# A change to a kernel

A Trainium2 kernel in raw Bass. Each change is traced through the code before it is run; then its result is given, and at the end why.

## The inputs

From the reference program:

~~~python
D_MODEL = 1024
BATCH = 1
SEQ = 256
DEPTH = 1
DEC_BATCH = 8
DEC_SEQ = 1
PAST_LEN = 2048
PAGE_SIZE = 128
D_CONV = D_MODEL
CONV_W = 3
N_RET_HEADS = 4
RET_DK = D_MODEL // N_RET_HEADS
RET_DV = 2 * RET_DK
RET_QK = N_RET_HEADS * RET_DK
RET_VDIM = N_RET_HEADS * RET_DV
RET_CHUNK = 128
ROPE_BASE = 10000.0
N_EXPERTS = 32
TOP_K = 4
D_FF = D_MODEL
SWIGLU_ALPHA = 1.702
SWIGLU_LIMIT = 7.0
EXPERT_BLOCK = 128
NORM_EPS = 1e-5
SPLIT_WIDTHS = (D_CONV, D_CONV, D_CONV, RET_QK, RET_QK, RET_VDIM, RET_VDIM, D_MODEL, D_MODEL)
N_IN_COLS = sum(SPLIT_WIDTHS)
kernel_name = "hybrid_conv_retention_moe_step"
_drawn_inputs = setup_inputs
def setup_inputs(seed: int = 0) -> dict:
    key = jax.random.key(seed)
    ks = jax.random.split(key, 20)
    f32 = jnp.float32
    nrm = lambda k, s, sc: jax.random.normal(k, s, f32) * sc
    return {
        "x_prompt": nrm(ks[0], (BATCH, SEQ, D_MODEL), 1.0),
        "x_sample": nrm(ks[1], (DEC_BATCH, DEC_SEQ, D_MODEL), 1.0),
        "state_conv": nrm(ks[2], (DEPTH, DEC_BATCH, CONV_W - 1, D_CONV), 0.5),
        "state_ret": nrm(ks[3], (DEPTH, DEC_BATCH, N_RET_HEADS, RET_DK, RET_DV), 0.1),
        "norm1": 1.0 + nrm(ks[4], (DEPTH, D_MODEL), 0.02),
        "w_in": nrm(ks[5], (DEPTH, D_MODEL, N_IN_COLS), D_MODEL ** -0.5),
        "conv_w": nrm(ks[6], (DEPTH, CONV_W, D_CONV), CONV_W ** -0.5),
        "w_a": nrm(ks[7], (DEPTH, D_CONV, D_MODEL), D_CONV ** -0.5),
        "w_b": nrm(ks[8], (DEPTH, RET_VDIM, D_MODEL), RET_VDIM ** -0.5),
        "w_o": nrm(ks[9], (DEPTH, D_MODEL, D_MODEL), D_MODEL ** -0.5),
        "norm2": 1.0 + nrm(ks[10], (DEPTH, D_MODEL), 0.02),
        "w_router": nrm(ks[11], (DEPTH, D_MODEL, N_EXPERTS), D_MODEL ** -0.5),
        "b_router": nrm(ks[12], (DEPTH, N_EXPERTS), 0.01),
        "w_e1": nrm(ks[13], (DEPTH, N_EXPERTS, D_MODEL, 2 * D_FF), D_MODEL ** -0.5),
        "b_e1": nrm(ks[14], (DEPTH, N_EXPERTS, 2 * D_FF), 0.02),
        "w_e2": nrm(ks[15], (DEPTH, N_EXPERTS, D_FF, D_MODEL), D_FF ** -0.5),
        "b_e2": nrm(ks[16], (DEPTH, N_EXPERTS, D_MODEL), 0.02),
        "norm_f": 1.0 + nrm(ks[17], (D_MODEL,), 0.02),
    }
def setup_inputs(seed=0):
    import zlib
    import numpy as np
    out = dict(_drawn_inputs(seed))
    spreads = {}
    factors = {'b_router': 2.813, 'b_e1': 5.501, 'b_e2': 6.277, 'norm_f': 2.87}
    for name, (base, spread) in spreads.items():
        noise = np.random.default_rng([zlib.crc32(name.encode()), seed]).standard_normal(out[name].shape)
        drawn = base * np.exp(spread * noise) if base else spread * noise
        out[name] = __import__('jax').numpy.asarray(drawn.astype(out[name].dtype))
    for name, factor in factors.items():
        out[name] = (out[name] * factor).astype(out[name].dtype)
    return out
~~~

## The kernel

This version passes the check below. Parts that the changes do not touch are left out, as marked.

~~~python
import concourse.bass as bass
from concourse import mybir
from contextlib import ExitStack
import numpy as np
F32 = mybir.dt.float32
BF16 = mybir.dt.bfloat16
I32 = mybir.dt.int32
ALU = mybir.AluOpType
ACT = mybir.ActivationFunctionType
AX = mybir.AxisListType
D = 1024
LP = 256
NS = 8
T = LP + NS
TT = 3
ROWS = (128, 128, NS)
KD = D // 128
H = 4
DK = D // H
DV = 2 * DK
NV = DV // 128
PAST = 2048
E = 32
TOP = 4
SLOTS = 64
PAIRS = E // 2
MAX_ROUNDS = -(-T // SLOTS)
# ... lines 28 to 34 left out
Y_BANKS = (4, 2)
ADD_TILES = ((0, 0), (0, 1), (1, 0), (1, 1))
TILE_ORDER = (2, 0, 1)
SPLITS = ((0, 2, 0, D), (0, 0, 0, D), (1, 2, 0, D), (1, 0, 0, D),
          (0, 1, 0, D // 2), (0, 1, D // 2, D), (1, 1, 0, D // 2), (1, 1, D // 2, D))
RANKED = 4096.0
RING = 12
CH = 2048
MIXER_CHUNKS = 5 * RING
W1_CHUNKS = 4
W2_CHUNKS = W1_CHUNKS // 2
# ... lines 46 to 53 stand in the diff
C_KDEC = C_TRI + 128
C_SLOT = C_KDEC + 2 * H
C_THR = C_SLOT + SLOTS
C_PICK = C_THR + MAX_ROUNDS
C_COS = C_PICK + E + 2
C_SIN, C_COSK, C_SINK = C_COS + T, C_COS + 2 * T, C_COS + 3 * T
C_MASK = C_COS + 4 * T
N_CONST = C_MASK + H * LP
# ... lines 62 to 87 left out
    for part in range(3):
        c[32 * part:32 * part + E, C_PICK:C_PICK + E + 2] = np.eye(E)[:, np.arange(E + 2) % E]
    return c
def mixer_parts():
# ... lines 92 to 104 left out
    yield from columns("w_in", 0, W_GA + 512, ("proj", ("ga", 1), 3))
    for n, w, c in (("wa", "w_a", 0), ("gb", "w_in", W_GB)):
        for g in range(2):
            yield from columns(w, 0, c + 512 * g, ("proj", (n, g), 3))
    for g in range(2):
        for half in range(2):
# ... lines 111 to 116 stand in the diff
    return np.ascontiguousarray(np.stack(parts)).reshape(MIXER_CHUNKS, 128, CH)
def laid_out_experts(inputs):
    w1 = np.asarray(inputs["w_e1"][0]).reshape(PAIRS, 2 * W1_CHUNKS, W1_KS, 128, 2 * D).transpose(0, 1, 3, 2, 4)
    w2 = np.asarray(inputs["w_e2"][0]).reshape(PAIRS, 2 * W2_CHUNKS, W2_FS, 128, D).transpose(0, 1, 3, 2, 4)
    out = np.empty((PAIRS, PAIR_CHUNKS, 128, WIDE), np.float32)
# ... lines 122 to 124 left out
def laid_out_tail(inputs):
    p = np.arange(128)
    same_row = (p[:, None] % 32 == p[None, :] % 32).astype(np.float32)
# ... lines 128 to 130 left out
DEFERRED = (2, 3)
# ... lines 132 to 134 left out
def mixer_order():
    main = []
    def proj(name, work=3.6):
# ... lines 138 to 153 left out
    order, due, held, summed, ends = [], [], [], [], []
    now, last, n = 0.0, 0.0, 0
    values_at = {}
    for event, work in main:
# ... lines 158 to 175 left out
        if n < H * NS and n // NS in values_at and now - values_at[n // NS] > VALUES_TO_STEP \
# ... lines 177 to 180 left out
            last = now
# ... lines 182 to 187 left out
    at = {e: i for i, e in enumerate(order)}
# ... lines 189 to 209 left out
        elif what in ("rsT", "kt"):
            use(event, TURN_BANK)
        elif what in ("sc", "ss"):
            use(event, SUM_BANK)
        elif what in ("out", "st"):
# ... lines 215 to 233 left out
def build(nc, a, o):
    order = mixer_order()
    plan, uses = bank_plan(order)
    ctx = ExitStack()
    with ctx:
        def sb(name, shape, dt=F32):
            return ctx.enter_context(nc.sbuf_tensor(name, shape, dt))
        def sem(name):
            return ctx.enter_context(nc.semaphore(name))
        ring = sb("ring", [128, RING, CH])
        hx = sb("hx", [128, TT, D])
        cst = sb("cst", [128, N_CONST])
# ... lines 246 to 254 left out
        arena = sb("arena", [128, 21700])
        def view(at, *dims):
            n = int(np.prod(dims))
            assert at + n <= 21700
            v = arena[:, at:at + n]
            if len(dims) == 2:
                v = v.rearrange("p (a b) -> p a b", a=dims[0])
            if len(dims) == 3:
                v = v.rearrange("p (a b c) -> p a b c", a=dims[0], b=dims[1])
            return v
# ... lines 265 to 285 left out
        S = [view(17480 + 1024 * n, 2, DV) for n in range(3)]
        vb = [view(20552 + 512 * n, DV) for n in range(2)]
# ... lines 288 to 290 left out
        aT = view(11880, KD, T)
        ctok = view(14000, D)
# ... lines 293 to 337 stand in the diff
        ident = cst[:, C_ID:C_ID + 128]
        tri = cst[:, C_TRI:C_TRI + 128]
        slot_no = cst[:, C_SLOT:C_SLOT + SLOTS]
        def mask(h, n):
            return cst[:, C_MASK + h * LP:C_MASK + h * LP + n]
        v_kept_dram = nc.dram_tensor("v_kept", (len(DEFERRED), 128, 2, DV), F32, kind="Internal").ap()
# ... lines 344 to 349 stand in the diff
        emptied = [sem(f"emptied{n}") for n in range(8)]
        x_in = [sem(f"x_in{t}") for t in range(TT)]
# ... lines 352 to 359 left out
        gate_sig, st_out = sem("gate_sig"), sem("st_out")
# ... lines 361 to 364 left out
        S_scaled, S_new, S_read = sem("S_scaled"), sem("S_new"), sem("S_read")
        rq_half, rq_ready, rq_used = sem("rq_half"), sem("rq_ready"), sem("rq_used")
# ... lines 367 to 372 stand in the diff
        part_ready, rest_ready, parts_zero = sem("part_ready"), sem("rest_ready"), sem("parts_zero")
        h_decode, xps_ready = sem("h_decode"), sem("xps_ready")
# ... lines 375 to 380 left out
        up_done, g_clip, u_clip, sig_ready, ug_ready, act_ready = (sem("up_done"), sem("g_clip"), sem("u_clip"),
# ... lines 382 to 385 left out
        hs_zero, hs_ready, tail_in, pad_zero = sem("hs_zero"), sem("hs_ready"), sem("tail_in"), sem("pad_zero")
# ... lines 387 to 407 left out
        def was_filled(eng, name):
            bank, n = plan[name]
            eng.wait_ge(filled[bank], n)
# ... lines 411 to 414 left out
        def _(sp):
            sp.dma_start(hx[0:NS, 2, :], a["x_sample"][:, 0, :]).then_inc(x_in[2], 16)
            for t in range(2):
                sp.dma_start(hx[:, t, :], a["x_prompt"][0, 128 * t:128 * (t + 1), :]).then_inc(x_in[t], 16)
            def load_tables(n):
                c = slice(TABLE_PARTS[n], TABLE_PARTS[n + 1])
                sp.dma_start(cst[:, c], a["tables"][:, c]).then_inc(cst_in[n], 16)
            load_tables(0)
            sp.dma_start(prow[R_STATE:R_STATE + 2 * NS, :], a["state_conv"][0].rearrange("b w d -> (b w) d")).then_inc(prow_in, 16)
            sp.dma_start(prow[R_CONV:R_CONV + 3, :], a["conv_w"][0]).then_inc(prow_in, 16)
            sp.dma_start(prow[R_NORM:R_NORM + 1, :], a["norm1"]).then_inc(prow_in, 16)
            sp.dma_start(prow[R_NORM2:R_NORM2 + 1, :], a["norm2"]).then_inc(prow_in, 16)
            mixer = [last for *_, last in mixer_parts()]
            assert len(mixer) == MIXER_CHUNKS
            def slot_free(n):
                was_filled(sp, mixer[n])
            for n in range(MIXER_CHUNKS):
                if n >= RING:
                    slot_free(n - RING)
                sp.dma_start(ring[:, n % RING, :], w_mixer[n]).then_inc(chunk[n % RING], 16)
                if n in (1, 3):
                    load_tables(1 + n // 2)
            def used(it, n):
                if n < 2 * W1_CHUNKS:
                    e, part = divmod(n, W1_CHUNKS)
                    if part == W1_CHUNKS - 1:
                        sp.wait_ge(up_done, 2 * it + (e + 1))
                    else:
                        sp.wait_ge(chunk_used, COUNTED * it + ((W1_CHUNKS - 1) * e + part + 1))
                else:
                    e, part = divmod(n - 2 * W1_CHUNKS, W2_CHUNKS)
                    if part == W2_CHUNKS - 1:
# ... lines 447 to 481 stand in the diff
            sp.wait_ge(y_scaled, 1)
            sp.dma_start(o["y_prompt"][0, 0:128, :], hx[:, 0, :]).then_inc(y_out, 16)
            sp.wait_ge(y_scaled, 2)
            sp.dma_start(o["y_prompt"][0, 128:256, 0:512], hx[:, 1, 0:512]).then_inc(y_out, 16)
            sp.wait_ge(y_out, 16 * 7)
        @block.gpsimd
        def _(pool):
# ... lines 489 to 497 left out
            src = a["state_ret"][0]
            total = H * NS
            def load(n):
# ... lines 501 to 504 left out
                pool.dma_start(S[n % 3], src[b, h].rearrange("(k p) v -> p k v", p=128)).then_inc(S_in[n % 3], 16)
            def load_v(n):
# ... lines 507 to 511 left out
                pool.dma_start(vb[n % 2], v_dram[h, b:b + 1, :].to_broadcast([128, DV])).then_inc(vb_in[n % 2], 16)
            pool.wait_ge(xn_ready, TT)
            pool.dma_start(router[:, :, :], a["w_router"][0].rearrange("(k p) e -> p k e", p=128)).then_inc(router_in, 16)
            pool.dma_start(router_b[:, :], a["b_router"].to_broadcast([128, E])).then_inc(router_in, 16)
# ... lines 516 to 520 left out
            for n in range(total):
# ... lines 522 to 525 left out
                if n + 2 < total:
                    load_v(n + 2)
                if 3 <= n + 2 < total:
# ... lines 529 to 541 stand in the diff
                pool.dma_start(v_kept[i], v_kept_dram[i]).then_inc(kept_in, 16)
                pool.dma_start(k_kept[i], k_kept_dram[i]).then_inc(kept_in, 16)
            pool.wait_ge(merged_ready, KD)
            pool.tensor_copy(pick[:, :, :], cst[:, C_PICK:C_PICK + 2].rearrange("p (e o) -> p e o", o=1)
                             .to_broadcast([128, 2, SLOTS])).then_inc(pick_ready, 1)
            pool.memset(xps[:, :], 0.0).then_inc(parts_zero, 1)
            def rest(i):
                part, t, lo, hi = SPLITS[i]
                n = ROWS[t]
                pool.wait_ge(part_ready, i + 1)
                is_part = xp[:, t, part, lo:hi] if t < 2 else sample_part[0:n, part, :]
                if part == 0:
                    src, dst = xn2[t][0:n, lo:hi], xn2[t][0:n, lo:hi]
                else:
                    src, dst = xn2[t][0:n, lo:hi], xp[:, t, 2, lo:hi] if t < 2 else sample_part[0:n, 2, :]
                    pool.wait_ge(rest_ready, SPLITS.index((0, t, lo, hi)) + 1)
# ... lines 558 to 565 stand in the diff
            pool.wait_ge(rounds_ready, 1)
            rounds = pool.value_load(rounds_i[0:1, 0:1], min_val=1, max_val=MAX_ROUNDS)
            pool.wait_ge(routed, 1)
            with pool.Fori(0, rounds) as r:
                with pool.Fori(0, PAIRS) as pair:
# ... lines 571 to 575 left out
                    pool.tensor_copy(pick[:, :, :],
                                     cst[:, bass.ds(e + C_PICK, 2)].rearrange("p (e o) -> p e o", o=1)
                                     .to_broadcast([128, 2, SLOTS])).then_inc(pick_ready, 1)
                pool.wait_ge(cols_ready, PAIRS * (r + 1))
                pool.tensor_tensor(rg[:, 0, :, :], rg[:, 0, :, :],
                                   cst[:, C_THR + 1:C_THR + 2].rearrange("p (a o) -> p a o", a=1).to_broadcast([128, TT, E + 2]),
# ... lines 582 to 587 stand in the diff
            for primed in (xg_lo,):
                ac.sem_inc(primed, PRIMED)
# ... lines 590 to 602 left out
            for event in order:
# ... lines 604 to 622 left out
                if what == "v":
                    t = which[1]
                    bank = read(ac, event)
                    if t < 2:
                        if t == 0 and h >= 1:
                            if h - 1 in DEFERRED:
                                was_filled(ac, ("out", h - 1, 1))
                                ac.wait_ge(saved, 32 * (DEFERRED.index(h - 1) + 1))
# ... lines 631 to 660 left out
                elif what == "st":
                    for g in range(2):
                        use = ("st", h, g)
                        bank = read(ac, use)
                        if g == 0 and h >= 1:
                            ac.wait_ge(st_out, 16 * h)
# ... lines 667 to 669 left out
                    ac.dma_start(o["ret_prompt"][0, 0, h].rearrange("(k p) v -> p k v", p=128), st[:, :, :]).then_inc(st_out, 16)
# ... lines 671 to 682 left out
                elif what == "ct":
                    bank = read(ac, event)
                    if h == 0:
                        ac.wait_ge(st_out, 16 * (H - len(DEFERRED)))
# ... lines 687 to 692 left out
                elif what == "proj":
# ... lines 694 to 704 left out
                    elif name in ("ga", "gb"):
                        bank = read(ac, event)
                        if name == "ga" and j == 0:
                            ac.wait_ge(rT_ready, H - 1 + g)
                        if (name, g, j) == ("gb", 0, 0):
                            was_filled(ac, ("proj", ("wa", 1), 3))
                        dst = (gas if name == "ga" else gbs)[:, 4 * g + j, :]
                        empties(ac.activation(dst, bank[:, 0:T], ACT.Sigmoid), event)
            def norm2(t):
                n = ROWS[t]
                ac.activation(squares2[t][0:n, :], hx[0:n, t, :], ACT.Square, accum_out=stat[0:n, t:t + 1]).then_inc(sumsq2, 1)
                ac.wait_ge(mean2, TILE_ORDER.index(t) + 1)
                ac.activation(stat[:, 6 + t:7 + t], stat[:, 3 + t:4 + t], ACT.Sqrt).then_inc(root2, 1)
            def split(part, t, lo=0, hi=D):
# ... lines 719 to 723 left out
                dst = xp[:, t, part, lo:hi] if t < 2 else sample_part[0:n, part, :]
                ac.activation(dst, xn2[t][0:n, lo:hi], ACT.Copy).then_inc(part_ready, 1)
# ... lines 726 to 744 left out
            for part in range(3):
                ac.activation(xps[32 * part:32 * part + NS, :], sample_part[0:NS, part, :], ACT.Copy).then_inc(xps_ready, 1)
            ac.wait_ge(hs_zero, 1)
            for j in range(4):
# ... lines 749 to 754 stand in the diff
            def low_half(g):
                ac.wait_ge(gathered, 2 * g + (1 + PRIMED))
# ... lines 757 to 763 stand in the diff
            state_half(0, 1)
            state_out(0)
            low_half(0)
            ac.wait_ge(below_max, 1)
            ac.activation(route[:, 3:6, :], route[:, 3:6, :], ACT.Exp).then_inc(gate_exp, 1)
# ... lines 769 to 774 left out
            rounds = ac.value_load(rounds_i[0:1, 0:1], min_val=1, max_val=MAX_ROUNDS)
            with ac.Fori(0, rounds) as r:
                with ac.Fori(0, PAIRS) as pair:
                    it = r * PAIRS + pair
                    ac.wait_ge(pg_turned, it + (1 + PRIMED))
                    ac.wait_ge(pad_zero, 1)
# ... lines 781 to 787 stand in the diff
                        ac.wait_ge(act_turned, 2 * it + e + 1)
                        ac.activation(actT[:, e, :], psum[TURN_BANKS[e]][:, :], ACT.Copy).then_inc(actT_ready, 1)
                    for e in range(2):
                        ac.wait_ge(down_done, 2 * it + e + 1)
                        ac.activation(ysb[SLOTS * e:SLOTS * (e + 1), 512:1024], psum[Y_BANKS[e]][64:128, :], ACT.Copy)\
                            .then_inc(y_hi_ready, 1)
            ac.activation(stat[:, 13:14], stat[:, 12:13], ACT.Sqrt)
            ac.wait_ge(added, ADDS * PAIRS * rounds + 1)
            ac.activation(squares3[:, 4, 0:256], hs[:, :], ACT.Square, accum_out=stat[:, 4:5]).then_inc(hs_squared, 1)
            for n, (t, c) in enumerate(ADD_TILES):
                ac.wait_ge(added, ADDS * PAIRS * rounds + (n + 2))
# ... lines 799 to 808 left out
                if n == 1:
                    ac.wait_ge(hs_summed, 1)
                    ac.activation(stat[:, 7:8], psum[3][:, 0:1], ACT.Sqrt, scale=1.0 / D, bias=stat[:, 15:16]).then_inc(hs_root, 1)
            ac.wait_ge(inv3, 2)
            ac.wait_ge(gained, 1)
            ac.activation(y_gained, y_gained, ACT.Copy, scale=stat[:, 11:12]).then_inc(y_last, 1)
# ... lines 815 to 821 stand in the diff
            for primed in (P_ready, xg_hi):
                v.sem_inc(primed, PRIMED)
# ... lines 824 to 828 left out
                v.wait_ge(dve, steps[0])
            def prepare_experts():
# ... lines 831 to 837 stand in the diff
                    own(v.memset(parts[3 * E:128, :], 0.0))
                    src = bias[0:E, :]
                    for part in range(3):
                        own(v.tensor_copy(bias_part[0:E, 0:n], src))
# ... lines 842 to 846 left out
                        src = bias_rest[0:E, 0:n]
                v.sem_inc(prepared, 1)
            def mean_to(src, dst, out_sem):
                v.tensor_scalar(dst, src, 1.0 / D, EPS, ALU.mult, ALU.add).then_inc(out_sem, 1)
# ... lines 851 to 869 left out
            v.tensor_copy(xsT[:, :, 0:NS], xnT[:, :, LP:T]).then_inc(xsT_ready, 1)
# ... lines 871 to 873 left out
            def rotate(event):
                _, (name, g), j = event
                dst, cs, sn = (qT, cos, sin) if name == "q" else (kT, cosk, sink)
# ... lines 877 to 885 left out
                v.tensor_tensor(dst[:, j - 1, :], rot[:, 0, :], rot[:, 1, :], ALU.subtract).then_inc(qk_ready, 1)
                v.tensor_tensor(dst[:, j, :], rot[:, 2, :], rot[:, 3, :], ALU.add).then_inc(qk_ready, 1)
# ... lines 888 to 1024 left out
            def logits(t):
# ... lines 1026 to 1045 left out
            for t in TILE_ORDER:
# ... lines 1047 to 1055 left out
                            turned(1, 0)
                else:
# ... lines 1058 to 1064 stand in the diff
                    own(logits(2))
                    empties(logits(0), "logits")
                    was_read(v, "logits")
# ... lines 1068 to 1074 left out
                    empties(v.tensor_tensor(hx[:, 1, 512:1024], hx[:, 1, 512:1024], bank[:, :], ALU.add), ("wo", 1, 1))
# ... lines 1076 to 1100 left out
            hot(P[:, 0:2, :], 0).then_inc(first_hot, 1)
            hot(P32, 1).then_inc(first_hot, 1)
# ... lines 1103 to 1109 left out
            hot(P[:, 4:6, :], 2).then_inc(P_ready, 1)
# ... lines 1111 to 1119 left out
            def high_half(g):
                v.wait_ge(gathered, 2 * g + (2 + PRIMED))
                v.tensor_copy(xgT[:, 4:8, :], psum[7][:, :].rearrange("p (k s) -> p k s", k=4)).then_inc(xg_hi, 1)
# ... lines 1123 to 1144 left out
            rounds = v.value_load(rounds_i[0:1, 0:1], min_val=1, max_val=MAX_ROUNDS)
            slots = slot_no.rearrange("p (o s) -> p o s", o=1).to_broadcast([128, 2 * TT, SLOTS])
            def per_slot(n):
                return rgc[:, n, :, :].rearrange("p t (e o) -> p (t e) o", o=1).to_broadcast([128, 2 * TT, SLOTS])
            def one_hots(g, it):
                v.wait_ge(cols_ready, g)
                v.wait_ge(gathered, 2 * g + PRIMED)
                v.tensor_tensor(P, slots, per_slot(0), ALU.is_equal).then_inc(P_ready, 1)
                v.wait_ge(P_ready, 2 * g + (1 + PRIMED))
                v.wait_ge(pg_turned, it + PRIMED)
                v.tensor_tensor(Pg, P, per_slot(1), ALU.mult).then_inc(P_ready, 1)
            def add_results(n):
                v.wait_ge(combined, ADDS * n + 1)
                v.tensor_tensor(hs[:, :], hs[:, :], psum[ADD_BANKS[0]][:, 0:256], ALU.add).then_inc(added, 1)
                for i, (t, c) in enumerate(ADD_TILES):
                    v.wait_ge(combined, ADDS * n + (i + 2))
                    v.tensor_tensor(hx[:, t, 512 * c:512 * (c + 1)], hx[:, t, 512 * c:512 * (c + 1)],
                                    psum[ADD_BANKS[i + 1]][:, :], ALU.add).then_inc(added, 1)
                v.wait_ge(added, ADDS * n + 2 * ADDS)
            def activate(it, e):
                v.wait_ge(up_done, 2 * it + (e + 1))
                v.tensor_scalar(gcl[:, e, :], psum[2 * e][:, :], LIMIT, None, ALU.min).then_inc(g_clip, 1)
                v.tensor_scalar(ucl[:, e, :], psum[2 * e + 1][:, :], LIMIT, -LIMIT, ALU.min, ALU.max).then_inc(u_clip, 1)
                v.wait_ge(g_clip, 2 * it + e + 1)
                v.wait_ge(u_clip, 2 * it + e + 1)
                v.scalar_tensor_tensor(ucl[:, e, :], ucl[:, e, :], 1.0, gcl[:, e, :], ALU.add, ALU.mult).then_inc(ug_ready, 1)
                v.wait_ge(ug_ready, 2 * it + e + 1)
                v.wait_ge(sig_ready, 2 * it + e + 1)
# ... lines 1173 to 1179 stand in the diff
                activate(it, 1)
                high_half(it + 1)
                for e in range(2):
                    v.wait_ge(down_done, 2 * it + e + 1)
                    v.tensor_copy(ysb[SLOTS * e:SLOTS * (e + 1), 0:512], psum[Y_BANKS[e]][0:64, :]).then_inc(y_ready, 1)
            with v.Fori(0, rounds) as r:
                expert_pair(r, 0, first=True)
                v.wait_ge(hs_ready, 4)
# ... lines 1188 to 1194 stand in the diff
            v.scalar_tensor_tensor(hs[:, :], hs[:, :], stat[:, 14:15], nfs, ALU.mult, ALU.mult).then_inc(hs_out, 1)
            for t, n in ((0, D), (1, D // 2)):
# ... lines 1197 to 1202 left out
        def _(pe):
            at = [0]
            for primed in (pg_turned, gathered, pick_read):
                pe.sem_inc(primed, PRIMED)
            def chunk_ready(n):
                pe.wait_ge(chunk[n % RING], 16 * (n // RING + 1))
            def weight(n, k):
                return ring[:, n % RING, 512 * k:512 * (k + 1)]
            first = {}
# ... lines 1212 to 1245 left out
            for event in order:
                what, *which = event
                if what == "proj":
# ... lines 1249 to 1252 left out
                    if (name, j) == (("wb", 0), 0):
                        pe.wait_ge(rT_ready, H)
# ... lines 1255 to 1378 left out
            def final_states(first, last):
                pe.wait_ge(kept_in, 32 * len(DEFERRED))
# ... lines 1381 to 1423 left out
            for b in (6, 7):
                pe.wait_ge(emptied[b], uses[b])
            pe.wait_ge(rest_ready, 4)
            pe.wait_ge(first_hot, 1)
            for half in range(2):
# ... lines 1429 to 1438 left out
                if half == 0:
                    pe.wait_ge(P_ready, 1 + PRIMED)
                    pe.wait_ge(xps_ready, 3)
                for k, out in outs:
                    ins = pe.matmul(out, xps[:, 128 * k:128 * (k + 1)], P[:, 4:6, :], start=False, stop=k % 4 == 3)
                ins.then_inc(gathered, 1)
# ... lines 1445 to 1451 stand in the diff
                pe.wait_ge(P_ready, 2 * g + (1 + PRIMED))
                pe.wait_ge(xg_lo, g + PRIMED)
                pe.wait_ge(xg_hi, g + PRIMED)
                for half in range(2):
                    for k in range(4 * half, 4 * half + 4):
# ... lines 1457 to 1463 left out
            def combine(n):
                pe.wait_ge(y_ready, 2 * n + 2)
                pe.wait_ge(y_hi_ready, 2 * n + 2)
                for j in range(4):
                    ins = pe.matmul(psum[ADD_BANKS[0]][32 * j:32 * (j + 1), 0:256], pgT[:, LP:LP + 32],
                                    ysb[:, 256 * j:256 * (j + 1)], start=True, stop=True)
                ins.then_inc(combined, 1)
# ... lines 1471 to 1486 stand in the diff
                            pe.wait_ge(xg_hi if k else xg_lo, g + (1 + PRIMED))
                        n = W1_CHUNKS * e + k // W1_KS
# ... lines 1489 to 1497 stand in the diff
                                    ins = pe.matmul(out, xgT[:, k, 64 * e:64 * (e + 1)],
                                                    held(n, 2 * D * (k % W1_KS) + c), start=False, stop=k == KD - 1)
                        if k >= 0 and k % W1_KS == W1_KS - 1:
                            ins.then_inc(up_done if k == KD - 1 else chunk_used, 1)
# ... lines 1502 to 1513 left out
                if first:
                    pe.wait_ge(kept_read, 2 * len(DEFERRED))
# ... lines 1516 to 1520 left out
                if first:
                    pe.wait_ge(emptied[2], uses[2])
# ... lines 1523 to 1527 left out
                for e in range(2):
                    pe.wait_ge(act_ready, 2 * it + e + 1)
                    for k in range(4):
# ... lines 1531 to 1539 stand in the diff
                    for f in range(KD):
                        n = 2 * W1_CHUNKS + W2_CHUNKS * e + f // W2_FS
                        if last and n == PAIR_CHUNKS - 1 and f < KD - 1:
                            pe.wait_ge(piece[f % W2_FS], 16 * r + 16)
# ... lines 1544 to 1564 stand in the diff
OUTPUTS = [("y_prompt", (1, LP, D)), ("y_sample", (NS, 1, D)), ("conv_prompt", (1, 1, 2, D)),
           ("ret_prompt", (1, 1, H, DK, DV)), ("conv_sample", (1, NS, 2, D)), ("ret_sample", (1, NS, H, DK, DV))]
# ... lines 1567 to 1580 left out
~~~

## The check

Each version is built for the chip and then run in the instruction-level simulator with its race detector on. The run must end, and the outputs must be finite and agree with the reference within bounds. A version can fail by a data race, a semaphore race, a deadlock, NaN or inf, wrong values, a read of memory that it has not written, or a refusal by the build. The simulator fills memory that was never written with NaN and refuses most reads of bytes that still belong to an earlier tile.

## Change 1, to the kernel above

~~~diff
--- before.py
+++ after.py
@@ -46,8 +46,11 @@
 W1_KS, W2_FS = KD // W1_CHUNKS, KD // W2_CHUNKS
 PAIR_CHUNKS = 2 * (W1_CHUNKS + W2_CHUNKS)
 WIDE = W1_KS * 2 * D
-WIDE_SLOTS = RING * CH // WIDE
-SLOT_CHUNKS = RING // WIDE_SLOTS
+SLOT_CHUNKS = WIDE // CH
+RING_SLOTS = RING // SLOT_CHUNKS
+WIDE_SLOTS = RING_SLOTS + 2
+USES = 2 * PAIR_CHUNKS // WIDE_SLOTS
+FIRST_ORDER = (0, 1, 2, 3, 6, 4, 5, 7, 8, 9, 10, 11)
 COUNTED = PAIR_CHUNKS - 4
 C_ID = 0
 C_TRI = C_ID + 128
@@ -111,6 +114,10 @@
             yield from columns("w_b", D * half, 512 * g, ("proj", ("wb", g), 3))
     for g in range(2):
         yield from columns("w_o", 0, 512 * g, ("wo", 1, g))
+def slot_of(half, n):
+    return (PAIR_CHUNKS * half + n) % WIDE_SLOTS
+def filling(two, half, n):
+    return USES * two + (PAIR_CHUNKS * half + n) // WIDE_SLOTS + 1
 def laid_out_mixer(inputs):
     parts = [inputs[name][0, row:row + 512, c:c + 512].reshape(4, 128, 512).transpose(1, 0, 2)
              for name, row, c, _ in mixer_parts()]
@@ -293,45 +300,45 @@
         merged = view(6592, KD, T)
         gas = merged
         gbs = view(8704, KD, T)
-        xn2 = [view(0, D), cst[:, C_COS:C_COS + D], view(2048, D)]
-        hT = view(3072, KD, T)
-        ws = view(5184, D)
-        route = view(5184, 20, E)
-        squares2 = [view(9240, D), view(9240 + 3 * D // 2, D), view(18172, D)]
-        xp = view(9240, 3 * 2 * D // 2).bitcast(BF16).rearrange("p (t n d) -> p t n d", n=3, t=2)
-        v_kept = [view(12824, 2, DV), view(17148, 2, DV)]
-        k_kept = [view(13848, 2, DK), view(14360, 2, DK)]
-        st_kept = [view(3072, 2, DV), view(4096, 2, DV)]
-        xps = view(12312, D // 2).bitcast(BF16)
-        P = view(8336, TT * 2 * SLOTS // 2).bitcast(BF16).rearrange("p (t s) -> p t s", s=SLOTS)
-        Pg = view(8528, TT * 2, SLOTS)
-        pick = view(8912, SLOTS).bitcast(BF16).rearrange("p (e s) -> p e s", e=2)
+        xn2 = [view(0, D), cst[:, C_COS:C_COS + D], view(1024, D)]
+        hT = view(8704, KD, T)
+        ws = view(0, D)
+        route = view(19168, 20, E)
+        squares2 = [view(10816, D), view(10816 + 3 * D // 2, D), view(18144, D)]
+        xp = view(10816, 3 * 2 * D // 2).bitcast(BF16).rearrange("p (t n d) -> p t n d", n=3, t=2)
+        v_kept = [view(15072, 2, DV), view(16096, 2, DV)]
+        k_kept = [view(17120, 2, DK), view(17632, 2, DK)]
+        st_kept = [view(1024, 2, DV), view(18144, 2, DV)]
+        xps = view(13888, D // 2).bitcast(BF16)
+        P = view(2048, TT * 2 * SLOTS // 2).bitcast(BF16).rearrange("p (t s) -> p t s", s=SLOTS)
+        Pg = view(14400, TT * 2, SLOTS)
+        pick = view(2240, SLOTS).bitcast(BF16).rearrange("p (e s) -> p e s", e=2)
         xgT = view(0, KD, 128)
         gcl = view(1024, 2, 512)
-        ucl = view(2048, 2, 512)
-        sig = view(3072, 2, 512)
-        acts = view(4096, 2, 512)
-        squares3 = view(1024, 5, D // 2)
-        y_gained = view(17148, D // 2)
-        actT = view(5120, 2, 512)
-        ysb = view(6144, D)
-        pgT = view(21244, LP + 32)
-        same_row = view(7456, 128)
-        nfs = view(7584, D // 4)
-        n2b = view(15100, D)
-        nfb = view(16124, D)
+        ucl = view(15072, 2, 512)
+        sig = view(16096, 2, 512)
+        acts = ucl
+        squares3 = view(10816, 5, D // 2)
+        y_gained = view(16096, D // 2)
+        actT = view(17120, 2, 512)
+        ysb = view(18144, D)
+        pgT = view(21344, LP + 32)
+        n2b = cst[:, C_COS + D:C_COS + 2 * D]
         b2 = view(17148, D)
         b1 = view(18172, 2 * D)
-        bp = view(20220, D).bitcast(BF16)
-        P32 = view(21532, 2, SLOTS)
-        bp2 = view(19708, D // 2).bitcast(BF16)
+        bp = view(20320, D).bitcast(BF16)
+        P32 = view(6464, 2, SLOTS)
+        bp2 = view(19808, D // 2).bitcast(BF16)
         bias_rest = view(10816, 2 * D)
         bias_part = view(12864, D).bitcast(BF16)
+        slots = [ring[:, SLOT_CHUNKS * n:SLOT_CHUNKS * (n + 1), :].rearrange("p a n -> p (a n)") for n in range(RING_SLOTS)]
+        slots += [view(2368, WIDE), view(6592, WIDE)]
+        same_row, nfs, nfb = slots[0][:, 0:128], slots[0][:, 128:384], slots[0][:, 384:384 + D]
         tri_b = sb("tri_b", [128, 128], BF16)
         ones_b = sb("ones_b", [128, 128], BF16)
         sel_b = sb("sel_b", [128, TT, E], BF16)
         rs_t = sb("rs_t", [128, 128])
-        sample_part = view(18172, 3 * D // 2).bitcast(BF16).rearrange("p (n d) -> p n d", n=3)
+        sample_part = view(10816 + 3 * D // 2, 3 * D // 2).bitcast(BF16).rearrange("p (n d) -> p n d", n=3)
         psum = [ctx.enter_context(nc.psum_tensor(f"bank{n}", [128, 512], F32)) for n in range(8)]
         cos, sin = cst[:, C_COS:C_COS + T], cst[:, C_SIN:C_SIN + T]
         cosk, sink = cst[:, C_COSK:C_COSK + T], cst[:, C_SINK:C_SINK + T]
@@ -344,6 +351,8 @@
         k_kept_dram = nc.dram_tensor("k_kept", (len(DEFERRED), 128, 2, DK), F32, kind="Internal").ap()
         v_dram = nc.dram_tensor("v_decode", (H, NS, DV), F32, kind="Internal").ap()
         chunk = [sem(f"chunk{n}") for n in range(RING)]
+        slot_in = [chunk[SLOT_CHUNKS * n] for n in range(RING_SLOTS)] + [sem("rT_slot_in"), sem("merged_slot_in")]
+        slot_base = [MIXER_CHUNKS // RING] * RING_SLOTS + [0, 0]
         chunk_used = sem("chunk_used")
         piece = [sem(f"piece{n}") for n in range(W2_FS - 1)]
         filled = [sem(f"filled{n}") for n in range(8)]
@@ -367,6 +376,7 @@
         sq_ready, sq_half, sq_sum = sem("sq_ready"), sem("sq_half"), sem("sq_sum")
         rT_ready, ctok_out, merged_ready = sem("rT_ready"), sem("ctok_out"), sem("merged_ready")
         saved, kept_in, kept_read = sem("saved"), sem("kept_in"), sem("kept_read")
+        kept_out = [sem(f"kept_out{n}") for n in range(len(DEFERRED))]
         prepared = sem("prepared")
         late_in = sem("late_in")
         sumsq2, mean2, root2 = sem("sumsq2"), sem("mean2"), sem("root2")
@@ -447,35 +457,46 @@
                         sp.wait_ge(down_done, 2 * it + (e + 1))
                     else:
                         sp.wait_ge(chunk_used, COUNTED * it + (2 * (W1_CHUNKS - 1) + (W2_CHUNKS - 1) * e + part + 1))
-            def load_pair(it, pair, first=False, last=False):
-                for n in range(PAIR_CHUNKS):
-                    at = SLOT_CHUNKS * (n % WIDE_SLOTS)
-                    dst = ring[:, at:at + SLOT_CHUNKS, :].rearrange("p a n -> p (a n)")
+            def load_pair(it, pair, half, first=False, last=False):
+                for n in FIRST_ORDER if first else range(PAIR_CHUNKS):
+                    at = slot_of(half, n)
+                    dst = slots[at]
                     src = w_pairs[bass.ds(pair, 1), n].rearrange("o p n -> p (o n)")
                     if n >= WIDE_SLOTS:
                         used(it, n - WIDE_SLOTS)
-                    elif first:
+                    elif not first:
+                        used(it - 1, n + PAIR_CHUNKS - WIDE_SLOTS)
+                    elif n < RING_SLOTS:
                         for part in range(SLOT_CHUNKS):
-                            slot_free(MIXER_CHUNKS - RING + at + part)
+                            slot_free(MIXER_CHUNKS - RING + SLOT_CHUNKS * at + part)
+                    elif n == RING_SLOTS:
+                        was_filled(sp, ("proj", ("wb", 1), 3))
                     else:
-                        used(it - 1, n + PAIR_CHUNKS - WIDE_SLOTS)
+                        was_filled(sp, ("wo", 1, 1))
+                        was_filled(sp, "logits")
+                        was_filled(sp, "last_logits")
                     if last and n == PAIR_CHUNKS - 1:
                         for f in range(W2_FS):
                             sp.dma_start(dst[:, D * f:D * (f + 1)], src[:, D * f:D * (f + 1)])\
-                                .then_inc(piece[f] if f < W2_FS - 1 else chunk[at], 16)
+                                .then_inc(piece[f] if f < W2_FS - 1 else slot_in[at], 16)
                     else:
-                        sp.dma_start(dst, src).then_inc(chunk[at], 16)
-            load_pair(0, 0, first=True)
-            with sp.Fori(1, PAIRS - 1) as pair:
-                load_pair(pair, pair)
-            load_pair(PAIRS - 1, PAIRS - 1, last=True)
+                        sp.dma_start(dst, src).then_inc(slot_in[at], 16)
+            def load_rest(r):
+                with sp.Fori(0, PAIRS // 2 - 1) as two:
+                    load_pair(r * PAIRS + two * 2 + 1, two * 2 + 1, 1)
+                    load_pair(r * PAIRS + two * 2 + 2, two * 2 + 2, 0)
+                load_pair(r * PAIRS + (PAIRS - 1), PAIRS - 1, 1, last=True)
+            load_pair(0, 0, 0, first=True)
+            load_rest(0)
             sp.wait_ge(rounds_ready, 1)
             rounds = sp.value_load(rounds_i[0:1, 0:1], min_val=1, max_val=MAX_ROUNDS)
             with sp.If(rounds > 1):
                 with sp.Fori(1, rounds) as r:
-                    with sp.Fori(0, PAIRS - 1) as pair:
-                        load_pair(r * PAIRS + pair, pair)
-                    load_pair(r * PAIRS + (PAIRS - 1), PAIRS - 1, last=True)
+                    load_pair(r * PAIRS, 0, 0)
+                    load_rest(r)
+            sp.wait_ge(up_done, 2 * PAIRS * rounds)
+            sp.dma_start(slots[0][:, 0:384], a["tail"]).then_inc(tail_in, 16)
+            sp.dma_start(nfb, a["norm_f"].rearrange("(o n) -> o n", o=1).to_broadcast([128, D])).then_inc(tail_in, 16)
             sp.wait_ge(hs_out, 1)
             for j in range(4):
                 sp.dma_start(o["y_sample"][:, 0, 256 * j:256 * (j + 1)], hs[32 * j:32 * j + NS, :]).then_inc(y_out, 16)
@@ -529,13 +550,12 @@
                     load(n + 2)
             for n in range(3):
                 pool.wait_ge(S_out[n], 16 * len(range(n, total, 3)))
-            pool.memset(pgT[:, T:LP + 32], 0.0).then_inc(pad_zero, 1)
             pool.wait_ge(rT_ready, H)
             was_filled(pool, ("ss", H - 1))
+            pool.memset(pgT[:, T:LP + 32], 0.0).then_inc(pad_zero, 1)
             pool.dma_start(b1[0:E, :], a["b_e1"][0]).then_inc(late_in, 16)
             pool.dma_start(b2[0:E, :], a["b_e2"][0]).then_inc(late_in, 16)
             pool.dma_start(n2b[:, :], a["norm2"][0:1, :].to_broadcast([128, D])).then_inc(late_in, 16)
-            pool.dma_start(nfb[:, :], a["norm_f"].rearrange("(o n) -> o n", o=1).to_broadcast([128, D])).then_inc(late_in, 16)
             pool.wait_ge(prepared, 1)
             pool.wait_ge(saved, 32 * len(DEFERRED))
             for i in range(len(DEFERRED)):
@@ -558,8 +578,6 @@
                 pool.tensor_tensor(dst, src, is_part, ALU.subtract).then_inc(rest_ready, 1)
             for i in range(4):
                 rest(i)
-            was_filled(pool, ("wo", 1, 1))
-            pool.dma_start(arena[:, 7456:7456 + 384], a["tail"]).then_inc(tail_in, 16)
             pool.wait_ge(gathered, 2 + PRIMED)
             for i in range(4, len(SPLITS)):
                 rest(i)
@@ -582,6 +600,7 @@
                                    ALU.subtract).then_inc(round_done, 1)
                 pool.wait_ge(round_done, r + 1)
             pool.wait_ge(added, ADDS * PAIRS * rounds + ADDS)
+            pool.wait_ge(tail_in, 32)
             pool.tensor_tensor(y_gained, hx[:, 1, 512:D], nfb[:, 512:D], ALU.mult).then_inc(gained, 1)
         @block.scalar
         def _(ac):
@@ -749,6 +768,7 @@
                 ac.activation(hs[32 * j:32 * j + NS, :], hx[0:NS, 2, 256 * j:256 * (j + 1)], ACT.Copy).then_inc(hs_ready, 1)
             for c in range(2):
                 was_read(ac, ("wo", 1, c))
+            ac.wait_ge(xps_ready, 3)
             norm2(1)
             split(0, 1, 0, D // 2)
             split(0, 1, D // 2, D)
@@ -757,7 +777,7 @@
                 ac.activation(xgT[:, 0:4, :], psum[6][:, :].rearrange("p (k s) -> p k s", k=4), ACT.Copy).then_inc(xg_lo, 1)
             def state_out(i):
                 ac.wait_ge(kept_read, 2 * (i + 1))
-                ac.dma_start(o["ret_prompt"][0, 0, DEFERRED[i]].rearrange("(k p) v -> p k v", p=128), st_kept[i]).then_inc(st_out, 16)
+                ac.dma_start(o["ret_prompt"][0, 0, DEFERRED[i]].rearrange("(k p) v -> p k v", p=128), st_kept[i]).then_inc(kept_out[i], 16)
             def state_half(i, g):
                 ac.activation(st_kept[i][:, g, :], read(ac, ("st", DEFERRED[i], g))[:, :], ACT.Copy).then_inc(kept_read, 1)
             state_half(0, 0)
@@ -781,7 +801,7 @@
                     ac.activation(pgT[:, 0:T], psum[TURN_BANKS[0]][:, 0:T], ACT.Copy).then_inc(pgT_ready, 1)
                     for e in range(2):
                         ac.wait_ge(g_clip, 2 * it + e + 1)
-                        ac.wait_ge(st_out, 16 * H)
+                        ac.wait_ge(kept_out[1], 16)
                         ac.activation(sig[:, e, :], gcl[:, e, :], ACT.Sigmoid, scale=ALPHA).then_inc(sig_ready, 1)
                     low_half(it + 1)
                     for e in range(2):
@@ -815,7 +835,9 @@
             ac.wait_ge(y_last, 1)
             ac.dma_start(o["y_prompt"][0, 128:256, 512:D], y_gained).then_inc(y_out, 16)
             ac.wait_ge(row0_out, 16)
-            ac.wait_ge(st_out, 16 * H)
+            ac.wait_ge(st_out, 16 * (H - len(DEFERRED)))
+            for out in kept_out:
+                ac.wait_ge(out, 16)
         @block.vector
         def _(v):
             steps = [0]
@@ -831,7 +853,7 @@
                 v.wait_ge(router_in, 32)
                 v.tensor_tensor(router[:, :, :], router[:, :, :], par[:, :, R_NORM2:R_NORM2 + 1].to_broadcast([128, KD, E]),
                                 ALU.mult).then_inc(router_ready, 1)
-                v.wait_ge(late_in, 64)
+                v.wait_ge(late_in, 48)
                 was_filled(v, ("proj", ("wa", 1), 3))
                 v.wait_ge(ctok_out, 32)
                 for bias, parts, n in ((b1, bp, 2 * D), (b2, bp2, D)):
@@ -1058,7 +1080,7 @@
                     was_read(v, ("wo", 2, 0))
                     v.tensor_tensor(hx[0:n, t, :], hx[0:n, t, :], ws[0:n, :], ALU.add).then_inc(h_decode, 1)
                     v.wait_ge(h_decode, 1)
-                    v.wait_ge(late_in, 64)
+                    v.wait_ge(late_in, 48)
                     own(v.memset(route[:, :, :], 0.0))
                 if t == 1:
                     read(v, "logits")
@@ -1173,7 +1195,9 @@
                 v.tensor_tensor(acts[:, e, :], ucl[:, e, :], sig[:, e, :], ALU.mult).then_inc(act_ready, 1)
             def expert_pair(r, pair, first=False):
                 it = r * PAIRS + pair
-                if not first:
+                if first:
+                    v.wait_ge(kept_out[0], 16)
+                else:
                     add_results(it - 1)
                 activate(it, 0)
                 one_hots(it + 1, it + 1)
@@ -1188,7 +1212,7 @@
                 with v.Fori(1, PAIRS) as pair:
                     expert_pair(r, pair)
                 add_results(r * PAIRS + (PAIRS - 1))
-            v.wait_ge(tail_in, 16)
+            v.wait_ge(tail_in, 32)
             v.wait_ge(hs_root, 1)
             v.reciprocal(stat[:, 14:15], stat[:, 7:8]).then_inc(hs_inv, 1)
             v.wait_ge(hs_inv, 1)
@@ -1445,7 +1469,6 @@
             rounds_at = rounds_i[0:1, 0:1]
             pe.wait_ge(rounds_ready, 1)
             rounds = pe.value_load(rounds_at, min_val=1, max_val=MAX_ROUNDS)
-            uses_before = MIXER_CHUNKS // RING
             pe.wait_ge(kept_read, 2)
             pe.wait_ge(emptied[1], uses[1])
             def gather(g):
@@ -1471,16 +1494,15 @@
                 for i, (t, c) in enumerate(ADD_TILES):
                     pe.matmul(psum[ADD_BANKS[i + 1]][:, :], pgT[:, 128 * t:128 * (t + 1)], ysb[:, 512 * c:512 * (c + 1)],
                               start=True, stop=True).then_inc(combined, 1)
-            def expert_pair(r, pair, first=False, last=False):
+            def expert_pair(r, pair, two, half, first=False, last=False):
                 it = r * PAIRS + pair
                 g = it
+                two = r * (PAIRS // 2) + two
                 def slot_ready(n):
-                    uses = PAIR_CHUNKS // WIDE_SLOTS
-                    pe.wait_ge(chunk[SLOT_CHUNKS * (n % WIDE_SLOTS)],
-                               16 * uses * it + 16 * (uses_before + n // WIDE_SLOTS + 1))
+                    at = slot_of(half, n)
+                    pe.wait_ge(slot_in[at], 16 * filling(two, half, n) + 16 * slot_base[at])
                 def held(n, at):
-                    at += SLOT_CHUNKS * CH * (n % WIDE_SLOTS)
-                    return ring[:, at // CH, at % CH:at % CH + 512]
+                    return slots[slot_of(half, n)][:, at:at + 512]
                 def first_layer(e, ks):
                     for k in ks:
                         if e == 0 and k in (0, 4):
@@ -1489,9 +1511,9 @@
                         if k >= 0 and k % W1_KS == 0:
                             slot_ready(n)
                         for q in range(2):
-                            for half in range(2):
-                                out = psum[2 * e + q][64 * half:64 * (half + 1), :]
-                                c = D * q + 512 * half
+                            for side in range(2):
+                                out = psum[2 * e + q][64 * side:64 * (side + 1), :]
+                                c = D * q + 512 * side
                                 if k < 0:
                                     pe.matmul(out, pick[:, e, :], bp[:, c:c + 512], start=True, stop=False)
                                 else:
@@ -1531,9 +1553,9 @@
                         ins = pe.transpose(psum[TURN_BANKS[e]][:, 128 * k:128 * (k + 1)], acts[:, e, 128 * k:128 * (k + 1)], ident)
                     ins.then_inc(act_turned, 1)
                 for e in range(2):
-                    for half in range(2):
-                        ins = pe.matmul(psum[Y_BANKS[e]][64 * half:64 * (half + 1), :], pick[:, e, :],
-                                        bp2[:, 512 * half:512 * (half + 1)], start=True, stop=False)
+                    for side in range(2):
+                        ins = pe.matmul(psum[Y_BANKS[e]][64 * side:64 * (side + 1), :], pick[:, e, :],
+                                        bp2[:, 512 * side:512 * (side + 1)], start=True, stop=False)
                     if e == 1:
                         ins.then_inc(pick_read, 1)
                     pe.wait_ge(actT_ready, 2 * it + (e + 1))
@@ -1544,21 +1566,22 @@
                         elif f % W2_FS == 0 or last and f == KD - 1:
                             slot_ready(n)
                         lhs = actT[:, e, 128 * (f % 4) + 64 * (f // 4):128 * (f % 4) + 64 * (f // 4) + 64]
-                        for half in range(2):
-                            ins = pe.matmul(psum[Y_BANKS[e]][64 * half:64 * (half + 1), :], lhs,
-                                            held(n, D * (f % W2_FS) + 512 * half), start=False, stop=f == KD - 1)
+                        for side in range(2):
+                            ins = pe.matmul(psum[Y_BANKS[e]][64 * side:64 * (side + 1), :], lhs,
+                                            held(n, D * (f % W2_FS) + 512 * side), start=False, stop=f == KD - 1)
                         if f % W2_FS == W2_FS - 1:
                             ins.then_inc(down_done if f == KD - 1 else chunk_used, 1)
             with pe.Fori(0, rounds) as r:
-                expert_pair(r, 0, first=True)
-                with pe.Fori(1, PAIRS - 1) as pair:
-                    expert_pair(r, pair)
-                expert_pair(r, PAIRS - 1, last=True)
+                expert_pair(r, 0, 0, 0, first=True)
+                with pe.Fori(0, PAIRS // 2 - 1) as two:
+                    expert_pair(r, two * 2 + 1, two, 1)
+                    expert_pair(r, two * 2 + 2, two + 1, 0)
+                expert_pair(r, PAIRS - 1, PAIRS // 2 - 1, 1, last=True)
                 pe.wait_ge(xg_lo, PAIRS * r + (PAIRS + 1 + PRIMED))
                 pe.wait_ge(xg_hi, PAIRS * r + (PAIRS + 1 + PRIMED))
                 combine(r * PAIRS + (PAIRS - 1))
             pe.wait_ge(hs_squared, 1)
-            pe.wait_ge(tail_in, 16)
+            pe.wait_ge(tail_in, 32)
             pe.matmul(psum[3][:, 0:1], same_row, stat[:, 4:5], start=True, stop=True).then_inc(hs_summed, 1)
 INPUTS = ["x_prompt", "x_sample", "state_conv", "state_ret", "norm1", "conv_w", "norm2",
           "w_router", "b_router", "b_e1", "b_e2", "norm_f"]
~~~

### Trace

1. Hunks in order.
- Constants: SLOT_CHUNKS, RING_SLOTS, WIDE_SLOTS, USES, FIRST_ORDER; helpers `slot_of`, `filling`.
- Arena views: most tail and expert views move. `acts = ucl`; `n2b` goes into `cst`; two wide slots go in the arena; `same_row, nfs, nfb` sit in slot 0; `sample_part` shares xp tile 1.
- Semaphores: `slot_in`, `kept_out`; with them the offsets in `slot_base`.
- SP: loader by slots, tail loads last.
- Pool: pad memset moves, nfb and tail loads go, `tail_in` 32.
- ACT: `xps_ready` wait, `kept_out` replaces part of `st_out`.
- DVE: `late_in` 48, `kept_out[0]`, `tail_in` 32.
- PE: slot addressing, pairs in twos.

2. Constants. W1_KS = 2, W2_FS = 4, WIDE = 4096, SLOT_CHUNKS = 2, RING_SLOTS = 6, WIDE_SLOTS = 8, PAIR_CHUNKS = 12, USES = 24/8 = 3. The arena slots are 2368..6464 and 6592..10688. No new sbuf tensor is added and the last view in the diff, `pgT`, ends at 21344 + 288 = 21632, below 21700.

3. Do slot numbers and fill counts agree? Pair 0, half 0: n 0..7 fill slots 0..7 (count 1), n 8..11 fill slots 0..3 (count 2). Pair 1, half 1: n 0..3 fill slots 4..7 (count 2), n 4..11 fill slots 0..7 (count 3). Pair 2 has two = 1: count 3 + 1 = 4, in slot 0. PE passes `two + 1` for that pair. Pair 15 is two 7, half 1; round 1 starts at two = 8, count 25, after 24 fills. `slot_base` adds 5 mixer fills for ring slots, 0 for the others. It agrees.

4. Is a slot freed before its refill? The previous holder of global chunk G is G-8. For n >= 8, `used(it, n - WIDE_SLOTS)`; otherwise `used(it - 1, n + 4)`, which is 12-8. Counted increments per pair are 6 + 2 = 8 = COUNTED. Pair 1 n=0 waits for pair 0 n=4 (slot 4, e=1 part 0): chunk_used 4. Right. The last chunk, n=11 of pair 15, goes to slot 7 in four pieces; three increment `piece`, the last `slot_in[7]`, and PE waits `slot_ready` at f = 7.

5. Does FIRST_ORDER stall? It loads n=6 after n=3, needing only wb filled; 4 and 5 need w_o chunks consumed; 7 needs wo, logits and last logits. None of those needs an expert load. PE reads 4 only after. No cycle. The plan entry for `"last_logits"` lies in lines left out.

6. Slot 6 (2368..6464): the name `rT_slot_in` and the wait on `("proj", ("wb", 1), 3)` say rT is the prior owner. Old hT, ws, route and `st_kept` lay here; all have moved (8704, 0, 19168, 1024/18144). P is 2048..2240, pick 2240..2304, P32 6464..6592. No overlap with either slot.

7. Slot 7 (6592..10688) holds merged and, now, hT at 8704..10816 over gbs. Could hT be written while gbs is read? The output projections follow `merged_ready` KD, and hT is filled from their results, so gbs is dead. The SP waits for wo (1,1), logits and last logits cover the PE readers; PE matmuls complete in program order, as the Trainium skill's TensorE page states.

8. `n2b` in cst covers C_COS+1024..C_COS+2048, over sink's tail and the masks (from +1056; the table ends at +2080). The DMA is issued after `pool.wait_ge(rT_ready, H)`. The last head's masked scores feed rT, so their reads are over. Three DMAs now give `late_in` 48, and both printed waits say 48.

9. `bp2` 19808..20320 overlaps b1 (18172..20220). It is written only in the second loop trip, after b1 has been read, each step through `own`. `bp` 20320..21344 meets bp2 and pgT end to end. route 19168..19808 meets squares2[2] (18144..19168) and bp2 exactly.

10. squares2[0] at 10816 now lies over bias_rest. Is it ordered? The old squares2[2] at 18172 lay on b1, so norm2 already had to follow bias preparation; norm2(0) comes after norm2(2) on ACT. The exact line of the call is left out, but DVE adds into hx come behind it too.

11. sample_part and xp tile 1 both use 12352..13888, as does squares2[1]. The new `ac.wait_ge(xps_ready, 3)` precedes `norm2(1)`. The three xps copies read all three parts; part 2 exists only after Pool's rest(2), which also ends Pool's reads of part 1 and of xn2[2]. Closed, given the wait before the part 2 copy in the lines left out.

12. xps (13888..14400) lies over the ends of aT and of ctok (14000 on). Pool passed `prepared`, which DVE gives after `ctok_out` 32, and `merged_ready` KD, which ends aT reads. Pg at 14400 is written by DVE, past the same wait.

13. Kept state: v_kept 15072..17120 and k_kept 17120..18144 load after `prepared`, so b2 is spent. st_kept[0] (1024..2048) over xn2[2] is written after step 11's wait. gcl over st_kept[0]: DVE waits `kept_out[0]` first. ucl over v_kept[0] waits up_done, after the PE's earlier final-state matmuls. sig waits `kept_out[1]`; ysb over st_kept[1] is reached by DVE through down_done, act_ready and sig_ready, behind that wait.

14. `acts = ucl`: may u for pair it+1 overwrite acts that PE still transposes? The write waits `up_done` 2(it+1)+e+1, which PE gives after pair it's transposes in program order. Within a pair, the in-place multiply waits `ug_ready` and `sig_ready`, and elements match one to one.

15. Deferred outputs: `st_out` now totals 32, matching `16 * (H - len(DEFERRED))`; each kept_out gets 16 and is waited at the end.

16. Tail: SP waits `up_done` 32*rounds, then fills slot 0 columns 0..1407. Slot 0's last content is chunk 4 of pair 15 (e=1, first layer), consumed by then. All three printed readers wait 32, the sum of both DMAs, so no partial count is trusted. squares3 over xp: the final prefetch gather was awaited by `low_half` and `high_half`, and `added` carries the latter to ACT. y_gained over sig waits the last `added`.

17. pgT's pad columns 21608..21632 lie past vb (ends 21576); `pgT[:, 0:T]` is written by ACT far after decode. No legality change: the new arena operands have the same partitions and dtypes; the renamed `side` loops keep their banks.

18. Forecast: no fault appears in the printed lines. The riskiest new access is the slot 7 load over merged and hT, closed by `was_filled(sp, "last_logits")`; next is sample_part under xp tile 1, closed by `ac.wait_ge(xps_ready, 3)`. What remains is hidden views around 2304..2368 and 15024..15100, and the hidden call order. A pass is expected.

Verdict before the run: it passes the check (chance of passing: 77 in 100).

### Result

The version passed the check. It also gave the right result on a Trainium2 chip.

## Why change 1 passed

A near version failed with a data race:

~~~text
RaceCondition: Single-core race (core 0)
WRITE(arena) without proper synchronization with prior op READ(arena) which is Activation instruction #195, but this WRITE is only synchronized with Activation instructions through #193.
Prior Instruction I-1596 : ACT Activation wait:S[part_ready]>=3 out=[dt.bfloat16@arena_set+27776:[[43400, 8], [1, 1024]]] in=[dt.bfloat16@arena_set+24704:[[43400, 8], [1, 1024]], 0, 1, 0] func=ActivationFunctionType.Copy  update:S[xps_ready]++1
[cut]
~~~

From that version to this one:

~~~diff
--- before.py
+++ after.py
@@ -769,4 +769,5 @@
             for c in range(2):
                 was_read(ac, ("wo", 1, c))
+            ac.wait_ge(xps_ready, 3)
             norm2(1)
             split(0, 1, 0, D // 2)
~~~

The change moves `sample_part` to `view(10816 + 3 * D // 2, ...)`, words 12352..13888. Tile 1 of `xp` covers the same words, and `squares2[1]` covers 12352..13376. The scalar engine reads `sample_part` in the three `xps` copies and later writes those words in `norm2(1)` and `split(0, 1, ...)`. `ac.wait_ge(xps_ready, 3)` stands between them. Each copy increments `xps_ready` once, so 3 means that all three have completed.

The near version differs only by lacking that line. Its message names prior instruction I-1596, with input offset 24704 and output offset 27776. Counted in bf16 elements these are words 12352 and 13888, so it is the `xps` copy of part 0. The unordered write to the arena is not named; likely it is the Square of `norm2(1)` into `squares2[1]`, the first printed write to those words after the copies. The message says that write is synchronized with Activation only through #193, while the read is #195.

The deciding rule follows from the message and from the one-line repair on the scalar engine: the checker does not take program order between two compute instructions of that engine as ordering a write after an earlier read. The Trainium skill calls the ScalarE queue strict FIFO and measures stale same-engine read-after-write; it does not measure this write-after-read. The near version on the chip: not run. This version passed there.

The trace in hindsight. The forecast was right. Step 11 decided it: it found the shared words and closed them with `ac.wait_ge(xps_ready, 3)`, though step 18 ranked the slot 7 load as riskier. Step 11 is false in one extent: "both use 12352..13888, as does squares2[1]"; that view holds 1024 words, 12352..13376. Step 12 is false in saying that `xps` lies over the end of `ctok`: `xps` is 13888..14400 and `ctok` is 14000..15024, so it covers the start of `ctok`; the ordering found there still holds. The other numbers recount correctly. Step 5 left the entry for `"last_logits"` open, step 10 rested on the left-out order of the `norm2` calls, and step 14 took the transposes' place on PE from lines partly left out. Step 18 named hidden views near 2304..2368 and 15024..15100 as a guess. The simulator and chip runs showed no failure from any of these.

To carry over. When a buffer is moved onto words that a later compute instruction of the same engine writes, check that a wait that covers that engine's earlier compute reads, or an explicit drain, stands before the write, because this checker does not accept program order for that.
